# A change to a kernel

A Trainium2 kernel in raw Bass. Each change is traced through the code before it is run; then its result is given, and at the end why.

## The inputs

From the reference program:

~~~python
D_MODEL = 1024
BATCH = 1
SEQ = 512
DEPTH = 1
MIX_WIDTH = D_MODEL
HEAD_DIM = 64
NSA_HEADS = 8
NSA_KV_GROUPS = 2
HEADS_PER_GROUP = NSA_HEADS // NSA_KV_GROUPS
NSA_WIDTH = NSA_HEADS * HEAD_DIM
KV_WIDTH = NSA_KV_GROUPS * HEAD_DIM
CONV_WIDTH = MIX_WIDTH - NSA_WIDTH
CONV_GROUPS = CONV_WIDTH // HEAD_DIM
CONV_K = 3
CMP_STRIDE = 16
CMP_BLOCK = 2 * CMP_STRIDE
CMP_HIDDEN = 128
SLC_BLOCK = 64
SLC_TOPK = 8
WINDOW = 256
Q_BLOCK = 64
FORCE_BONUS = 1.0e4
N_BUCKETS = 32
MAX_DISTANCE = 128
MEM_HEADS = 4
MEM_HEAD_DIM = 64
MEM_WIDTH = MEM_HEADS * MEM_HEAD_DIM
MEM_LEN = 256
FFN_HIDDEN = -(-8 * D_MODEL // (3 * 256)) * 256
RMS_EPS = 1e-6
NEG_INF = -1e30
IN_SIZES = (NSA_WIDTH,) + (KV_WIDTH,) * 6 + (3 * NSA_HEADS,) + (CONV_WIDTH,) * 3
IN_WIDTH = sum(IN_SIZES)
IN_SPLITS = tuple(int(s) for s in np.cumsum(IN_SIZES)[:-1])
CHUNK = 64
LEFT_CHUNKS = 8
A_HEADS = 8
A_HEAD_DIM = 64
A_WIDTH = A_HEADS * A_HEAD_DIM
REL_CLIP = 128
B_HEADS = 4
B_HEAD_DIM = 128
def setup_inputs(seed=0):
    out = dict(first_inputs(seed))
    for name, value in second_inputs(seed + 1).items():
        if name != "x":
            out[name + "_2"] = value
    return out
def setup_inputs(seed=0):
    import zlib
    import numpy as np
    out = dict(_drawn_inputs(seed))
    spreads = {}
    factors = {'b_ada_2': 6.157,
     'norm1_g_2': 8.0,
     'conv_w_2': 4.907,
     'conv_b_2': 64.0,
     'b_igate_2': 64.0,
     'b_fgate_2': 5.329,
     'rel_bias_2': 8.0,
     'mlstm_norm_g_2': 22.005,
     'norm2_g_2': 8.0,
     'final_g_2': 7.875}
    for name, (base, spread) in spreads.items():
        noise = np.random.default_rng([zlib.crc32(name.encode()), seed]).standard_normal(out[name].shape)
        drawn = base * np.exp(spread * noise) if base else spread * noise
        out[name] = __import__('jax').numpy.asarray(drawn.astype(out[name].dtype))
    for name, factor in factors.items():
        out[name] = (out[name] * factor).astype(out[name].dtype)
    return out
~~~

## The kernel

This version passes the check below. Parts that the changes do not touch are left out, as marked.

~~~python
from contextlib import ExitStack
import math
import numpy as np
import concourse.bass as bass
from concourse import mybir
F32 = mybir.dt.float32
F32R = mybir.dt.float32r
U32 = mybir.dt.uint32
ALU = mybir.AluOpType
ACT = mybir.ActivationFunctionType
AX = mybir.AxisListType
P = 128
T = 512
NT = T // P
D = 1024
KD = D // P
NH, HD = 8, 64
# ... lines 18 to 23 left out
RING = 4
ARENA = 28400
PH = 8
TOPK = 16
# ... lines 28 to 39 stand in the diff
BIG = 1e30
QS = -0.125
SMALL = {}
def small_columns():
    at = 0
# ... lines 45 to 75 left out
def weight_stream(i):
# ... lines 77 to 85 left out
    for w in (i["cmp_k_w1"][0], i["cmp_v_w1"][0]):
        one = w.reshape(4, 8, HD, P).transpose(0, 2, 1, 3).reshape(4, HD, 1024)
# ... lines 88 to 108 left out
    ab = np.concatenate([tile_k(i["w_branch_a_2"][0]), tile_k(i["w_branch_b_2"][0])], axis=2)
    for m in range(KD):
        out += [ga[m:m + 1], ab[m:m + 1], gb[m:m + 1]]
    out.append(tile_k(i["w_out_2"][0]))
    out.append(tile_k(i["w_peer_q_2"][0]))
    keys = i["peer_sub_keys_2"][0].reshape(2, 8, P, P)
# ... lines 115 to 121 stand in the diff
KINDS = ("S" * 24 + "R" * 8 + "S" * (8 + 8) + "SSAAA" * 4 + "SSAA" * (KF - 4) + "S" * 24
         + "S" * (8 + 8 + 2 + 4 + 4 + 4) + "SSS" * KD + "S" * (8 + 16) + "RR")
def buckets(n):
    large = 16 + np.floor(np.log(np.maximum(n, 1) / 16) / math.log(8) * 16 + 1e-9).astype(np.int64)
    return np.where(n < 16, n, np.minimum(large, 31))
def spread(table, index, keep):
    out = np.full((table.shape[0],) + index.shape, -BIG, np.float32)
    out[:, keep] = table[:, index[keep]]
    return np.moveaxis(out, 0, 1).reshape(P, -1)
# ... lines 131 to 141 left out
def smalls(i):
# ... lines 143 to 150 left out
    a["w2k"] = np.concatenate([w2k, none, none, w2k], axis=1)
    a["w2v"] = i["cmp_v_w2"][0]
    return np.concatenate([a[n] for n in SMALL], axis=1)
def build(nc, weights, x_in, mem_in, smalls_in, consts_in, sel_in, win_in, cmp_in, band_in, out):
    ctx = ExitStack()
    with ctx:
        def sb(name, shape, dt=F32):
# ... lines 158 to 165 stand in the diff
        h_base = nc.sbuf_base + -nc.sbuf_base % 32
        hT = sb("hT", [P, 2 * KD, T])
        small = sb("small", [P, N_SMALL])
        const = sb("const", [P, N_CONST])
        sq = sb("sq", [P, 2, T])
        rms = sb("rms", [P, T])
        full = sb("full", [P, T])
        rstd = sb("rstd", [P, T])
        mod = sb("mod", [P, 48])
# ... lines 175 to 181 stand in the diff
            assert first + n <= ARENA, (first, dims)
            v = arena[:, first:first + n]
            names = " ".join("abcd"[:len(dims)])
            return v if len(dims) == 1 else v.rearrange(
                f"p ({names}) -> p {names}", **{"abcd"[k]: dims[k] for k in range(len(dims))})
# ... lines 187 to 208 left out
        def split(name, base, first, *dims):
            return nc.alloc_sbuf_tensor_at(name, [P] + list(dims), F32R, offset=base + 4 * first)
        h_split = split("h_split", h_base, 0, 2, KD, T)
# ... lines 212 to 237 left out
        rows = at(26048, 4, T)
# ... lines 239 to 253 left out
        chosen = kept[:, :, 0:3 * P]
        expd = kept[:, :, 3 * P:4 * P]
        s_top = at(16384, 16, TOPK)
        i_topf = at(16640, 16, TOPK)
        best = at(16896, PH, TOPK)
        a_f = at(17024, PH, TOPK)
        b_f = at(17152, PH, TOPK)
        gsum = at(17280, 2, NT, PH)
        i_top = at(17344, 16, TOPK).bitcast(U32)
# ... lines 263 to 279 stand in the diff
        rowmask = const[:, C_ROW:C_ROW + 1]
        def sm(name, k=0, n=1, rows=P):
            a = SMALL[name][0] + k
            return small[0:rows, a:a + n]
# ... lines 284 to 288 left out
        tile_loaded = [sem(f"tile_loaded{n}") for n in range(RING)]
# ... lines 290 to 337 left out
        x3_ready = sem("x3_ready")
# ... lines 339 to 359 left out
        score_out = sem("score_out")
        best_ready = sem("best_ready")
        best_exp = sem("best_exp")
# ... lines 363 to 370 stand in the diff
        g_loaded = [sem("gates_loaded0"), sem("gates_loaded1")]
        w_hi_ready = sem("w_hi_ready")
        w_lo_ready = sem("w_lo_ready")
        expert_done = sem("expert_tile_done")
        gelu_ready = sem("gelu_ready")
        act_stored = [sem(f"act_stored{n}") for n in range(2)]
        act_loaded = [sem(f"act_loaded{n}") for n in range(AS)]
        weighed_ready = sem("weighed_ready")
        p_hi_ready = sem("p_hi_ready")
        p_lo_ready = sem("p_lo_ready")
# ... lines 381 to 428 left out
            return i // NH + 1
        def wait(eng, semaphore, value):
            if not isinstance(value, int) or value > 0:
# ... lines 432 to 442 stand in the diff
                sp.dma_start(ring[:, slot, :], weights[n]).then_inc(tile_loaded[slot], 16)
            sp.wait_ge(x_loaded, 16 * KD)
            for n in range(BEFORE):
# ... lines 446 to 498 stand in the diff
            sp.wait_ge(out_stored, 16 * KD)
        @block.gpsimd
        def _(pool):
            def negate(biases_):
                for b in biases_:
                    v = b.rearrange("p a b -> p (a b)") if len(b.shape) == 3 else b.rearrange("p a b c -> p (a b c)")
                    nc.gpsimd.tensor_scalar(v, v, -1.0, None, ALU.mult).then_inc(bias_negated, 1)
            def add_square(idx, k):
# ... lines 507 to 515 left out
                nc.gpsimd.tensor_tensor(rms[:, :], before, sq[:, n % 2, :], ALU.add).then_inc(sq_summed, 1)
            count = 0
            for n, kind in enumerate(KINDS):
# ... lines 519 to 525 left out
                nc.gpsimd.tensor_tensor(w_split[:, (count - 1) % 2, 1, :], ring[:, n % RING, :],
                                        w_split[:, (count - 1) % 2, 0, :], ALU.subtract).then_inc(w_ready, 1)
                for idx, name in POOLED.items():
# ... lines 529 to 541 stand in the diff
            def link(ins, n=[0]):
                n[0] += 1
                ins.then_inc(act_chain, 1)
                act_e.wait_ge(act_chain, n[0])
            for k in range(KD):
                act_e.dma_start(xT[:, k, :], x_in[k]).then_inc(x_loaded, 16)
# ... lines 548 to 555 left out
            def root(idx, width, free=T):
                act_e.wait_ge(sq_summed, norm_base[idx + 1])
                wait(act_e, normed, plain_norms[idx])
                wait(act_e, low_ready, splits_before(idx))
                a.activation(rms[:, 0:free], bank[7][:, 0:free], ACT.Sqrt, bias=eps[:, 0:1],
                             scale=1.0 / width).then_inc(rms_ready, 1)
            def norm(idx, src, width, free=T, ready=None):
                for k in range(NORMS[idx]):
                    if ready:
                        act_e.wait_ge(*ready(k))
                    square(idx, k, src, free)
                root(idx, width, free)
# ... lines 568 to 798 left out
            for m in range(KD):
                j = first["branch"] + 4 * m
                for g in range(2):
# ... lines 802 to 804 left out
                    wait(act_e, full_ready, split_base["y2"] + m if m else 0)
# ... lines 806 to 809 left out
            for k in range(KD):
                weight_high(first["w_out2"] + k)
                act_e.wait_ge(*taken(first["w_out2"] + k))
                square(9, k, lambda k: xT[:, k, :])
            root(9, D)
            highs(9, h_split, shift=lambda k: mod[:, 24 + k:25 + k])
            for k in range(16):
                take(first["pq"] + k, pq[:, k, :])
            for n in range(4 * NT):
                t, q = divmod(n, 4)
# ... lines 820 to 895 stand in the diff
            chain = [0]
            def link(ins):
                chain[0] += 1
                ins.then_inc(dve_chain, 1)
                dve.wait_ge(dve_chain, chain[0])
# ... lines 901 to 905 left out
            def value(name, k, make, free=T):
                n = split_base[name] + k
                wait(dve, low_ready, n - 1)
                make(k, whole(n)[:, 0:free]).then_inc(full_ready, 1)
            def low(name, k, dst, free=T, shift=None):
                n = split_base[name] + k
                dve.wait_ge(high_ready, n + 1)
                if shift is not None:
                    v.scalar_tensor_tensor(out=dst(1), in0=whole(n)[:, 0:free], scalar=shift(k), in1=dst(0),
                                           op0=ALU.add, op1=ALU.subtract).then_inc(low_ready, 1)
# ... lines 916 to 923 left out
            def norm(idx, src, dst, gain, free=T, shift=None, add=False):
                dve.wait_ge(rms_ready, idx + 1)
                link(v.reciprocal(rstd[:, 0:free], rms[:, 0:free]))
                if idx in split_base:
                    def one(k, out_):
                        return v.scalar_tensor_tensor(out=out_, in0=src(k), scalar=gain(k), in1=rstd[:, 0:free],
                                                      op0=ALU.mult, op1=ALU.mult)
                    split_all(idx, one, dst, free, shift)
                    return
                for k in range(NORMS[idx]):
                    one = v.scalar_tensor_tensor(out=src(k) if add else dst(k), in0=src(k), scalar=gain(k),
                                                 in1=rstd[:, 0:free], op0=ALU.mult, op1=ALU.mult)
                    if add:
                        link(one)
                        v.tensor_tensor(dst(k), dst(k), src(k), ALU.add).then_inc(normed, 1)
                    else:
                        one.then_inc(normed, 1)
            def leave(group, heads, col, where, gate=None, adds=None):
# ... lines 942 to 951 left out
                part = full[:, 0:heads * HD].rearrange("p (h d) -> p h d", h=heads)
# ... lines 953 to 981 left out
            for kv in range(2):
                for half in range(2):
                    one = v.tensor_tensor(placed[:, 2 * kv + half, :].rearrange("p (n j) -> p n j", j=16),
# ... lines 985 to 1123 left out
            for i in range(BH * NT + 1):
# ... lines 1125 to 1142 left out
                if i >= 1 and (i - 1) % NT == NT - 1:
                    h = (i - 1) // NT
                    dve.wait_ge(lpv_done, h + 1)
                    for t in range(NT):
# ... lines 1147 to 1152 left out
                        v.tensor_scalar(hb_tok[:, t, h * P:(h + 1) * P], o[:, 0:P], d, None,
                                        ALU.mult).then_inc(lnum_out, 1)
# ... lines 1155 to 1161 left out
            v.tensor_reduce(den[:, 0:16], hsq.rearrange("p t (h d) -> p (t h) d", h=BH), AX.X, ALU.add).then_inc(hb_sq, 1)
            dve.wait_ge(hb_rms, 1)
            link(v.reciprocal(den[:, 0:16], den[:, 16:32]))
            for n in range(16):
                t, h = divmod(n, BH)
                o = hb_tok[:, t, h * P:(h + 1) * P]
                v.tensor_scalar(o, o, den[:, n:n + 1], None, ALU.mult).then_inc(hb_ready, 1)
# ... lines 1169 to 1173 left out
            for m in range(KD):
                j = first["branch"] + 4 * m
                for g in range(2):
                    dve.wait_ge(evac_act, taken(j + 3 * g)[1])
                    dve.wait_ge(proj_done, j + g + 2)
                    v.tensor_tensor(gate_ab[:, 2 + g, :], bank[bank_of[j + 1 + g]][:, :], gate_ab[:, g, :],
                                    ALU.mult).then_inc(evac_dve, 1)
# ... lines 1181 to 1185 left out
            for k in range(8):
                j = first["w_out2"] + k
                dve.wait_ge(proj_done, j + 1)
                v.scalar_tensor_tensor(out=xT[:, k, :], in0=bank[bank_of[j]][:, :], scalar=mod[:, 16 + k:17 + k],
                                       in1=xT[:, k, :], op0=ALU.mult, op1=ALU.add).then_inc(evac_dve, 1)
            dve.wait_ge(evac_dve, taken(first["w_out2"] + 7)[1])
            norm(9, lambda k: xT[:, k, :], lambda part, k: h_split[:, part, k, :], lambda k: gmod[:, 8 + k:9 + k],
                 shift=lambda k: mod[:, 24 + k:25 + k])
            def each(n, op):
# ... lines 1195 to 1242 stand in the diff
                one = v.tensor_reduce(gsum[:, 0, t, :], by_head(expd[:, t]), AX.X, ALU.add)
# ... lines 1244 to 1299 stand in the diff
        @block.tensor
        def _(pe):
            mm = nc.tensor.matmul
# ... lines 1303 to 1306 left out
            def weight():
                n = tile[0]
                tile[0] += 1
                if KINDS[n] == "R":
                    pe.wait_ge(tile_loaded[n % RING], 16 * (n // RING + 1))
# ... lines 1312 to 1325 left out
            def norm(idx, free=T):
                for k in range(NORMS[idx]):
                    square_sum(idx, k, free)
            def sum_over_partitions(idx):
                pe.wait_ge(sq_summed, norm_base[idx] + KD - 1)
                pe.wait_ge(rms_ready, idx)
                mm(bank[7][:, :], ones, rms[:, :], start=True, stop=True).then_inc(sq_summed, 1)
# ... lines 1333 to 1345 left out
            def products(out_, w, x, start=True, stop=True):
                product(out_, w[0], x[0], start=start, stop=False)
                product(out_, w[0], x[1], start=False, stop=False)
                return product(out_, w[1], x[0], start=False, stop=stop, last=stop)
# ... lines 1350 to 1390 left out
            def attend(u0, g0, units, per, q, k, blocks, head, vals):
                def scores(i):
# ... lines 1393 to 1395 left out
                    mm(bank[S_BANK[u % 4]][:, 0:P * blocks(i)], q(i), k(i), start=True, stop=True).then_inc(qk_done, 1)
# ... lines 1397 to 1414 left out
                for pair in range(units // 2 + 2):
# ... lines 1416 to 1418 left out
                    for half in range(2):
                        if pair >= 2:
                            values(2 * (pair - 2) + half)
                        if 1 <= pair <= units // 2:
# ... lines 1423 to 1431 stand in the diff
                    if c >= 2:
                        pe.wait_ge(free, base + c - 1)
                    for t in range(NT):
                        last = nc.tensor.transpose(bank[2 + c % 2][:, t * P:(t + 1) * P],
                                                   src[:, t, c * P:(c + 1) * P], ident)
# ... lines 1437 to 1443 left out
            for kv in range(2):
                for j in range(32):
# ... lines 1446 to 1448 left out
                    for g in range(2):
                        rows_ = slice(g * HD, (g + 1) * HD)
# ... lines 1451 to 1669 left out
            for t in range(NT):
                for q in range(4):
                    if t:
                        pe.wait_ge(score_out, 4 * (t - 1) + q + 1)
                    for j in range(4 * q, 4 * q + 4):
                        last = product(bank[2 + q][:, (j % 4) * P:(j % 4 + 1) * P], pq[:, j, t * P:(t + 1) * P],
                                       keys[j // 8][:, (j % 8) * P:(j % 8 + 1) * P], start=True, stop=True,
# ... lines 1677 to 1730 stand in the diff
    import concourse.bacc as _bacc
    from concourse import mybir as _mybir
# ... lines 1733 to 1751 left out
~~~

## The check

Each version is built for the chip and then run in the instruction-level simulator with its race detector on. The run must end, and the outputs must be finite and agree with the reference within bounds. A version can fail by a data race, a semaphore race, a deadlock, NaN or inf, wrong values, a read of memory that it has not written, or a refusal by the build. The simulator fills memory that was never written with NaN and refuses most reads of bytes that still belong to an earlier tile.

## Change 1, to the kernel above

~~~diff
--- before.py
+++ after.py
@@ -28,12 +28,17 @@
 NE = 128
 JB = 8
 NB = NE // JB
-CHOICE = 7
-SPREAD = 8
-QUADS = (4, 3, 3, 3, 3, 0, 0, 0)
-TB = T // SPREAD
+CHOICE = 11
+TD = T - P
+ND = NT - 1
+SPREAD = 4
+QUADS = (5, 4, 4, 4, 4, 3, 0, 0)
+TB = TD // SPREAD
 GT = 16
 HOT = 16
+HB = 8
+PICKS = 128
+GR = 7
 AS = 4
 PS = 4
 EPS = 1e-6
@@ -115,7 +120,8 @@
     out.append(keys.transpose(0, 3, 1, 2).reshape(2, P, 1024))
     u = i["peer_u_2"][0].reshape(P, P, KD, P).transpose(1, 3, 2, 0).reshape(P, P, 1024)
     v = i["peer_v_2"][0].reshape(P, P, D).transpose(1, 0, 2)
-    out += [u, v]
+    rows = i["peer_u_2"][0].reshape(P, P, D).transpose(1, 0, 2)
+    out += [u, v, rows]
     return np.concatenate(out, axis=0)
 ADA = [3] * 4 + [2] * (KF - 4)
 ADA_AT = [sum(ADA[:m]) for m in range(KF + 1)]
@@ -158,8 +164,8 @@
             return ctx.enter_context(nc.sbuf_tensor(name, shape, dt))
         def sem(name):
             return ctx.enter_context(nc.semaphore(name))
-        gates_dram = nc.dram_tensor("gates_spread", (NB, P, T, JB), F32, kind="Internal").ap()
-        acts_dram = nc.dram_tensor("expert_acts", (NE, P, T), F32, kind="Internal").ap()
+        gates_dram = nc.dram_tensor("gates_spread", (NB, P, TD, JB), F32, kind="Internal").ap()
+        acts_dram = nc.dram_tensor("expert_acts", (NE, P, TD), F32, kind="Internal").ap()
         ring = sb("ring", [P, RING, D])
         xT = sb("xT", [P, KD, T])
         w_split = sb("weight_split", [P, 2, 2, D], F32R)
@@ -175,7 +181,10 @@
         condT = sb("condT", [P, 8])
         gmod = sb("gmod", [P, 16])
         eps = sb("eps", [P, 2])
+        if (nc.sbuf_base + -nc.sbuf_base % 32) % 64:
+            sb("up_to_a_line", [P, 8])
         arena_base = nc.sbuf_base + -nc.sbuf_base % 32
+        assert arena_base % 64 == 0
         arena = sb("arena", [P, ARENA])
         def at(first, *dims):
             n = int(np.prod(dims))
@@ -263,17 +272,26 @@
         c_top = at(17600, PH, TOPK).bitcast(U32)
         c_hi = at(17728, PH, TOPK).bitcast(U32)
         c_lo = at(17856, PH, TOPK).bitcast(U32)
-        chosenT = at(17984, 3, T)
-        cur = at(19520, 3, TB)
+        chosenT = at(17984, 3, TD)
+        row_of = at(19136, 2, PICKS)
+        row_at = at(19392, 2, PICKS).bitcast(U32)
+        dots = at(19648, PICKS)
+        gate0 = at(19776, PICKS)
+        coef = at(19904, PICKS)
+        gathered_rows = at(21056, GR, D)
         hot1 = at(0, HOT, P)
         hot2 = at(2048, HOT, P)
         stage = at(4096, 2, NB, GT * JB)
-        act = at(19800, 2, T)
-        gblk = at(0, 2, T, JB)
-        act_in = at(8192, AS, T)
-        weighed = at(10240, 2, T)
-        p_split = split("weighted_split", arena_base, 11264, PS, 2, T)
-        bank = [ctx.enter_context(nc.psum_tensor(f"bank{n}", [P, T], F32)) for n in range(8)]
+        act = at(20096, 2, TD)
+        gblk = at(0, 2, TD, JB)
+        act_in = at(8192, AS, TD)
+        weighed = at(10240, 2, TD)
+        p_split = split("weighted_split", arena_base, 11264, PS, 2, TD)
+        peer_tok = at(0, NT, D)
+        bank = [ctx.enter_context(nc.psum_tensor(f"bank{n}", [P, T], F32)) for n in range(6)]
+        wide = ctx.enter_context(nc.psum_tensor("bank6_and_7", [P, 2 * T], F32))
+        bank += [wide[:, 0:T], wide[:, T:2 * T]]
+        OUT_BANK = ((2, 3, 4), (5, 0, 1))
         ident = const[:, C_ID:C_ID + P]
         ones = const[:, C_ONE:C_ONE + P]
         iota = const[:, C_IOTA:C_IOTA + P]
@@ -363,8 +381,17 @@
         chosen_ready = sem("chosen_ready")
         chosen_turned = sem("chosen_turned")
         chosen_out = sem("chosen_out")
-        cur_ready = sem("cur_ready")
-        hot_ready = sem("hot_ready")
+        rows_ready = sem("rows_of_picks_ready")
+        x_rows = sem("x_rows_in_bank")
+        gathered = [sem(f"rows_gathered{n}") for n in range(GR)]
+        gather_used = sem("gathered_rows_used")
+        dots_gelu = sem("dots_gelu")
+        acc_copied = sem("gathered_sum_copied")
+        half_done = sem("first_half_done")
+        peer_copied = sem("peer_out_copied")
+        peer_turned = sem("peer_out_turned")
+        column_ready = sem("one_hot_column_ready")
+        hot_ready = sem("one_hot_batch_ready")
         hot_used = sem("hot_used")
         staged = sem("staged")
         stored = [sem("gates_stored0"), sem("gates_stored1")]
@@ -432,11 +459,33 @@
                 eng.wait_ge(semaphore, value)
         block = ctx.enter_context(nc.Block())
         n_tiles = weights.shape[0]
-        BEFORE = n_tiles - 2 * NE
+        BEFORE = n_tiles - 3 * NE
         assert BEFORE == len(KINDS)
         def freed(n):
             kind = KINDS[n]
             return {"S": w_ready, "R": raw_used, "A": ada_used}[kind], KINDS[:n + 1].count(kind)
+        TOP_DOTS = 60
+        SPREAD_DOTS = (PICKS - TOP_DOTS) // SPREAD
+        FIRST_SPREAD = (CHOICE + 1) * JB
+        AXPY_FROM = 4
+        def dots_by_batch(batch):
+            done, b = divmod(batch, TB // HB)
+            return TOP_DOTS + done * SPREAD_DOTS + -(-(b + 1) * SPREAD_DOTS // (TB // HB))
+        def axpys_by(e):
+            return min(max((e - AXPY_FROM + 1) * 14 // 13, 0), PICKS)
+        def gather_after(j):
+            if j < GR:
+                return 20 + j // 2
+            n = j - GR
+            if n < TOP_DOTS:
+                return 20 + (n + 1) * 5 // 4 + 2
+            if n < PICKS:
+                done, r = divmod(n - TOP_DOTS, SPREAD_DOTS)
+                return FIRST_SPREAD + JB * done + r * 4 // SPREAD_DOTS + 1
+            e = 0
+            while axpys_by(e) < n - PICKS + 1:
+                e += 1
+            return NE + e + 2
         @block.sync
         def _(sp):
             def load(n, slot):
@@ -446,53 +495,39 @@
                 if n >= RING:
                     sp.wait_ge(*freed(n - RING))
                 load(n, n % RING)
-            def tile(e, i=0, used=None):
-                sp.wait_ge(*(used or (w_lo_ready, i * JB + (e - RING + 1))))
-                load(i * JB + (BEFORE + e), (BEFORE + e) % RING)
-            def hidden(e, i=0):
-                sp.wait_ge(gelu_ready, i * JB + (e + 1))
-                sp.dma_start(acts_dram[i * JB + e], act[:, e % 2, :]).then_inc(act_stored[e % 2], 16)
-            def act_back(e, i=0):
-                wait(sp, weighed_ready, i * (2 * JB) + (e - AS + 1))
-                sp.dma_start(act_in[:, e % AS, :], acts_dram[i * (2 * JB) + e]).then_inc(act_loaded[e % AS], 16)
-            def gates(b, i=0):
-                wait(sp, weighed_ready, i * (2 * JB) + (b - 1) * JB)
-                sp.dma_start(gblk[:, b % 2], gates_dram[i * 2 + b]).then_inc(g_loaded[b % 2], 16)
+            def tile(e):
+                sp.wait_ge(*(freed(BEFORE + e - RING) if e < RING else (w_lo_ready, e - RING + 1)))
+                load(BEFORE + e, (BEFORE + e) % RING)
+            def hidden(e):
+                sp.wait_ge(gelu_ready, e + 1)
+                sp.dma_start(acts_dram[e], act[:, e % 2, :]).then_inc(act_stored[e % 2], 16)
+            def act_back(e):
+                wait(sp, weighed_ready, e - AS + 1)
+                sp.dma_start(act_in[:, e % AS, :], acts_dram[e]).then_inc(act_loaded[e % AS], 16)
+            def gates(b):
+                wait(sp, weighed_ready, (b - 1) * JB)
+                sp.dma_start(gblk[:, b % 2], gates_dram[b]).then_inc(g_loaded[b % 2], 16)
             for e in range(RING):
-                tile(e, used=freed(BEFORE + e - RING))
-            with sp.Fori(0, NB - 1) as i:
-                for e in range(JB):
-                    hidden(e, i)
-                    tile(e + RING, i)
-            for e in range(JB):
-                if e == JB - 2:
+                tile(e)
+            for e in range(NE):
+                if e == NE - 2:
                     for n in range(2):
-                        sp.wait_ge(stored[n], 16 * (T // GT // 2))
-                    sp.wait_ge(hot_used, T)
+                        sp.wait_ge(stored[n], 16 * (TD // GT // 2))
+                    sp.wait_ge(hot_used, TD)
                     gates(0)
                     for first_ in range(AS - 1):
                         act_back(first_)
-                hidden(NE - JB + e)
-                tile(NE - JB + e + RING)
+                hidden(e)
+                tile(e + RING)
             for n in range(2):
                 sp.wait_ge(act_stored[n], 16 * (NE // 2))
-            def second(b, i=0, last=False):
-                if not last:
-                    gates(b + 1, i)
-                for j in range(JB):
-                    e = b * JB + j
-                    if not last or j < JB - AS + 1:
-                        act_back(e + AS - 1, i)
-                    if not last or j < JB - RING:
-                        sp.wait_ge(w_lo_ready, i * (2 * JB) + (NE + e + 1))
-                        load(i * (2 * JB) + (BEFORE + NE + RING + e), (BEFORE + e) % RING)
-            second(0)
-            second(1)
-            with sp.Fori(0, NB // 2 - 2) as i:
-                second(2, i)
-                second(3, i)
-            second(NB - 2)
-            second(NB - 1, last=True)
+            for e in range(NE):
+                if e % JB == 0 and e + JB < NE:
+                    gates(e // JB + 1)
+                if e + AS - 1 < NE:
+                    act_back(e + AS - 1)
+                if e + RING < NE:
+                    tile(NE + e + RING)
             for k in range(KD):
                 sp.wait_ge(normed, plain_norms[10] + k + 1)
                 sp.dma_start(out[k], hT[:, k, :]).then_inc(out_stored, 16)
@@ -529,13 +564,25 @@
                     for k in range(1, KD):
                         if tile_of[first[name] + k] + 2 == count:
                             add_square(idx, k)
-            def split_low(e, i=0):
-                pool.wait_ge(w_hi_ready, i * JB + (e + 1))
+            def split_low(e):
+                pool.wait_ge(w_hi_ready, e + 1)
                 nc.gpsimd.tensor_tensor(w_split[:, e % 2, 1, :], ring[:, (BEFORE + e) % RING, :],
                                         w_split[:, e % 2, 0, :], ALU.subtract).then_inc(w_lo_ready, 1)
-            with pool.Fori(0, 2 * NE // JB) as i:
-                for e in range(JB):
-                    split_low(e, i)
+            expert_rows = weights.rearrange("n p d -> (n p) d")
+            def gather(j):
+                if j == 0:
+                    pool.wait_ge(rows_ready, 1)
+                wait(pool, gather_used, j - GR + 1)
+                pick = row_at[:, j // PICKS, j % PICKS:j % PICKS + 1]
+                nc.gpsimd.indirect_dma_start(gathered_rows[:, j % GR, :], None, expert_rows,
+                                             bass.IndirectOffsetOnAxis(ap=pick, axis=0)).then_inc(gathered[j % GR], 16)
+            issued = 0
+            for e in range(2 * NE):
+                split_low(e)
+                while issued < 2 * PICKS and gather_after(issued) <= e:
+                    gather(issued)
+                    issued += 1
+            assert issued == 2 * PICKS
         @block.scalar
         def _(act_e):
             a = nc.scalar
@@ -820,76 +867,67 @@
                 act_e.wait_ge(score_done, n + 1)
                 a.activation(s_all[:, t, 4 * q:4 * q + 4, :], bank[2 + q].rearrange("p (a b) -> p a b", a=4),
                              ACT.Copy).then_inc(score_out, 1)
-            def split_high(e, i=0, step=JB):
+            def split_high(e):
                 n = BEFORE + e
-                act_e.wait_ge(tile_loaded[n % RING], i * (16 * step // RING) + 16 * (n // RING + 1))
-                wait(act_e, expert_done, i * step + (e - 1))
+                act_e.wait_ge(tile_loaded[n % RING], 16 * (n // RING + 1))
+                wait(act_e, expert_done, e - 1)
                 a.activation(w_split[:, e % 2, 0, :], ring[:, n % RING, :], ACT.Copy).then_inc(w_hi_ready, 1)
-            def gelu(e, i=0):
-                act_e.wait_ge(expert_done, i * JB + (e + 1))
-                wait(act_e, act_stored[e % 2], i * (16 * JB // 2) + 16 * (e // 2))
-                a.activation(act[:, e % 2, :], bank[e % 2][:, :], ACT.Gelu_apprx_tanh).then_inc(gelu_ready, 1)
+            def gelu(e):
+                act_e.wait_ge(expert_done, e + 1)
+                wait(act_e, act_stored[e % 2], 16 * (e // 2))
+                a.activation(act[:, e % 2, :], bank[e % 2][:, 0:TD], ACT.Gelu_apprx_tanh).then_inc(gelu_ready, 1)
+            def stage_gates(n):
+                half, q = n // 4 % 2, n % 4
+                act_e.wait_ge(hot_used, 4 * n + 4)
+                if q == 0:
+                    wait(act_e, stored[half], 16 * (n // 8))
+                a.activation(
+                    stage[:, half].rearrange("p b (t j) -> p b t j", t=GT)[:, :, 4 * q:4 * q + 4, :].rearrange(
+                        "p b t j -> p t b j"),
+                    bank[2 + n % 3][:, :].rearrange("p (t b j) -> p t b j", t=4, j=JB), ACT.Copy).then_inc(staged, 1)
+                if q == 3:
+                    act_e.wait_ge(staged, n + 1)
+                    act_e.dma_start(
+                        gates_dram.rearrange("b p t j -> p b (t j)")[:, :, n // 4 * GT * JB:(n // 4 + 1) * GT * JB],
+                        stage[:, half]).then_inc(stored[half], 16)
             act_e.wait_ge(w_used, KINDS.count("S"))
             split_high(0)
             split_high(1)
-            for e in range(JB):
+            for e in range(NE):
                 split_high(e + 2)
                 gelu(e)
-            with act_e.Fori(0, CHOICE - 1) as i:
-                for e in range(JB, 2 * JB):
-                    split_high(e + 2, i)
-                    gelu(e, i)
-            for e in range(CHOICE * JB, (CHOICE + 1) * JB):
-                split_high(e + 2)
-                gelu(e)
-                if e == CHOICE * JB:
+                if e == CHOICE * JB + 2:
                     act_e.wait_ge(best_ready, 1)
                     a.activation(expd, expd, ACT.Exp).then_inc(best_exp, 1)
-            def stage_gates(n, i=0):
-                half, q = n // 4 % 2, n % 4
-                act_e.wait_ge(hot_used, i * (TB) + 4 * n + 4)
-                if q == 0:
-                    wait(act_e, stored[half], i * (16 * TB // GT // 2) + 16 * (n // 8))
-                a.activation(
-                    stage[:, half].rearrange("p b (t j) -> p b t j", t=GT)[:, :, 4 * q:4 * q + 4, :].rearrange(
-                        "p b t j -> p t b j"),
-                    bank[2 + n % 4][:, :].rearrange("p (t b j) -> p t b j", t=4, j=JB), ACT.Copy).then_inc(staged, 1)
-                if q == 3:
-                    act_e.wait_ge(staged, i * (TB // 4) + n + 1)
-                    act_e.dma_start(
-                        gates_dram.rearrange("b p t j -> p b (t j)")[
-                            :, :, bass.ds(i * (TB * JB) + n // 4 * GT * JB, GT * JB)],
-                        stage[:, half]).then_inc(stored[half], 16)
-            def spread_block(i):
-                for j in range(JB):
-                    e = (CHOICE + 1) * JB + j
-                    split_high(e + 2, i)
-                    gelu(e, i)
+                if e >= FIRST_SPREAD:
+                    done, j = divmod(e - FIRST_SPREAD, JB)
                     for n in range(sum(QUADS[:j]), sum(QUADS[:j + 1])):
-                        stage_gates(n, i)
-            spread_block(0)
-            with act_e.Fori(1, SPREAD) as i:
-                spread_block(i)
-            def weighted_high(e, i=0):
-                act_e.wait_ge(weighed_ready, i * (2 * JB) + e + 1)
+                        stage_gates(done * (TB // 4) + n)
+            def weighted_high(e):
+                act_e.wait_ge(weighed_ready, e + 1)
                 if e >= PS:
-                    act_e.wait_ge(expert_done, i * (2 * JB) + NE + e - PS + 1)
+                    act_e.wait_ge(expert_done, NE + e - PS + 1)
                 a.activation(p_split[:, e % PS, 0, :], weighed[:, e % 2, :], ACT.Copy).then_inc(p_hi_ready, 1)
-            def second(b, i=0):
-                for e in range(b * JB, (b + 1) * JB):
-                    if e >= 2:
-                        split_high(NE + e, i, 2 * JB)
-                    if e + 1 < NE:
-                        weighted_high(e + 1, i)
             weighted_high(0)
-            for b in range(2):
-                second(b)
-            with act_e.Fori(0, NB // 2 - 2) as i:
-                second(2, i)
-                second(3, i)
-            for b in range(NB - 2, NB):
-                second(b)
-            norm(10, lambda k: xT[:, k, :], D, ready=lambda k: (x3_ready, min(k + 2, KD)))
+            for e in range(NE):
+                if e >= 2:
+                    split_high(NE + e)
+                if e + 1 < NE:
+                    weighted_high(e + 1)
+                if e == AXPY_FROM - 3:
+                    act_e.wait_ge(gather_used, PICKS)
+                    a.activation(dots, dots, ACT.Gelu_apprx_tanh).then_inc(dots_gelu, 1)
+            act_e.wait_ge(gather_used, 2 * PICKS)
+            a.activation(peer_tok[:, 0, :], wide[:, :], ACT.Copy).then_inc(acc_copied, 1)
+            for c in range(2):
+                if c == 0:
+                    act_e.wait_ge(half_done, 1)
+                else:
+                    act_e.wait_ge(expert_done, 2 * NE)
+                for t in range(ND):
+                    a.activation(peer_tok[:, 1 + t, c * T:(c + 1) * T], bank[OUT_BANK[c][t]][:, :],
+                                 ACT.Copy).then_inc(peer_copied, 1)
+            norm(10, lambda k: xT[:, k, :], D, ready=lambda k: (x3_ready, k + 1))
         @block.vector
         def _(dve):
             v = nc.vector
@@ -1195,48 +1233,86 @@
                 for g in range(n):
                     one = op(g)
                 link(one)
+            def dot(j):
+                if j == 0:
+                    dve.wait_ge(x_rows, 1)
+                dve.wait_ge(gathered[j % GR], 16 * (j // GR + 1))
+                rows_ = gathered_rows[:, j % GR, :]
+                v.tensor_tensor_reduce(rows_, rows_, wide[:, :], 1.0, 0.0, ALU.mult, ALU.add,
+                                       dots[:, j:j + 1]).then_inc(gather_used, 1)
+            dotted = [0]
+            def dots_to(n):
+                while dotted[0] < n:
+                    dot(dotted[0])
+                    dotted[0] += 1
+            def between(t):
+                if t and dotted[0] < TOP_DOTS // ND * t:
+                    dots_to(dotted[0] + 1)
             dve.wait_ge(score_out, 4 * NT)
             for t in range(NT):
                 each(16, lambda g: v.max(s_top[:, g, 0:8], s_all[:, t, g, :]))
+                between(t)
                 each(16, lambda g: v.max_index(i_top[:, g, 0:8], s_top[:, g, 0:8], s_all[:, t, g, :]))
+                between(t)
                 each(16, lambda g: v.match_replace(s_left[:, g, :], s_top[:, g, 0:8], s_all[:, t, g, :], -3.0e38))
+                between(t)
                 each(16, lambda g: v.max(s_top[:, g, 8:16], s_left[:, g, :]))
+                between(t)
                 each(16, lambda g: v.max_index(i_top[:, g, 8:16], s_top[:, g, 8:16], s_left[:, g, :]))
+                between(t)
                 tops = s_top.rearrange("p (h b) k -> p h b k", b=2)
                 shape = [P, PH, TOPK, TOPK]
                 for h in range(PH):
                     one = v.tensor_tensor(cand[:, h], tops[:, h, 0, :].unsqueeze(2).to_broadcast([P, TOPK, TOPK]),
                                           tops[:, h, 1, :].unsqueeze(1).to_broadcast([P, TOPK, TOPK]), ALU.add)
                 link(one)
+                between(t)
                 flat = lambda c, h: c[:, h].rearrange("p a b -> p (a b)")
                 each(PH, lambda h: v.max(best[:, h, 0:8], flat(cand, h)))
+                between(t)
                 each(PH, lambda h: v.max_index(c_top[:, h, 0:8], best[:, h, 0:8], flat(cand, h)))
+                between(t)
                 each(PH, lambda h: v.match_replace(flat(cand_left, h), best[:, h, 0:8], flat(cand, h), -3.0e38))
+                between(t)
                 each(PH, lambda h: v.max(best[:, h, 8:16], flat(cand_left, h)))
+                between(t)
                 each(PH, lambda h: v.max_index(c_top[:, h, 8:16], best[:, h, 8:16], flat(cand_left, h)))
+                between(t)
                 link(v.tensor_tensor(expd[:, t].rearrange("p (h k) -> p h k", h=PH), best,
                                      best[:, :, 0:1].to_broadcast([P, PH, TOPK]), ALU.subtract))
+                between(t)
                 v.tensor_scalar(c_hi, c_top, 4, None, ALU.logical_shift_right)
                 link(v.tensor_scalar(c_lo, c_top, 15, None, ALU.bitwise_and))
                 v.tensor_copy(a_f, c_hi)
                 v.tensor_copy(b_f, c_lo)
                 link(v.tensor_copy(i_topf, i_top))
+                between(t)
                 for half, rank in ((0, a_f), (1, b_f)):
                     for h in range(PH):
                         one = v.tensor_tensor(eqs[:, h], rank[:, h, :].unsqueeze(2).to_broadcast([P, TOPK, TOPK]),
                                               iota[:, 0:TOPK].unsqueeze(1).to_broadcast([P, TOPK, TOPK]), ALU.is_equal)
                     link(one)
+                    between(t)
                     for h in range(PH):
                         one = v.tensor_tensor(eqs[:, h], eqs[:, h],
                                               i_topf[:, 2 * h + half, :].unsqueeze(1).to_broadcast([P, TOPK, TOPK]),
                                               ALU.mult)
                     link(one)
+                    between(t)
                     one = v.tensor_reduce(chosen[:, t, half * P:(half + 1) * P],
                                           eqs.rearrange("p h k a -> p (h k) a"), AX.X, ALU.add)
                     if t == NT - 1 and half:
                         one.then_inc(best_ready, 1)
                     else:
                         link(one)
+                    between(t)
+                if t == 0:
+                    for n, base in enumerate((BEFORE + 2 * NE, BEFORE + NE)):
+                        link(v.tensor_scalar(row_of[:, n, :], chosen[:, 0, P:2 * P], float(P), float(base * P),
+                                             ALU.mult, ALU.add))
+                        link(v.tensor_tensor(row_of[:, n, :], row_of[:, n, :], chosen[:, 0, 0:P], ALU.add))
+                    v.tensor_copy(row_at, row_of).then_inc(rows_ready, 1)
+            dots_to(TOP_DOTS)
             dve.wait_ge(best_exp, 1)
             by_head = lambda a: a.rearrange("p (h k) -> p h k", h=PH)
             for t in range(NT):
@@ -1244,56 +1320,71 @@
             link(one)
             link(v.reciprocal(gsum[:, 1], gsum[:, 0]))
             for t in range(NT):
-                v.tensor_tensor(by_head(chosen[:, t, 2 * P:3 * P]), by_head(expd[:, t]),
-                                gsum[:, 1, t, :].unsqueeze(2).to_broadcast([P, PH, TOPK]),
-                                ALU.mult).then_inc(chosen_ready, 1)
-            for t in range(NT):
+                gates_ = chosen[:, t, 2 * P:3 * P] if t else gate0
+                one = v.tensor_tensor(by_head(gates_), by_head(expd[:, t]),
+                                      gsum[:, 1, t, :].unsqueeze(2).to_broadcast([P, PH, TOPK]), ALU.mult)
+                if t:
+                    one.then_inc(chosen_ready, 1)
+                else:
+                    link(one)
+            v.tensor_copy(bank[5][:, 0:P], iota)
+            for t in range(ND):
                 dve.wait_ge(chosen_turned, t + 1)
                 v.tensor_copy(chosenT[:, :, t * P:(t + 1) * P],
-                              bank[4 + t % 2][:, 0:3 * P].rearrange("p (a b) -> p a b", a=3)).then_inc(chosen_out, 1)
-            dve.wait_ge(chosen_out, NT)
-            def one_hots(i):
-                many = TB
-                wait(dve, hot_ready, i * (2 * many))
-                v.tensor_copy(cur, chosenT[:, :, bass.ds(i * many, many)]).then_inc(cur_ready, 1)
-                dve.wait_ge(cur_ready, i + 1)
-                for t in range(many):
-                    wait(dve, hot_used, i * many + t - HOT + 1)
-                    v.tensor_scalar(hot1[:, t % HOT, :], iota, cur[:, 0, t:t + 1], None,
-                                    ALU.is_equal).then_inc(hot_ready, 1)
-                    v.tensor_scalar(hot2[:, t % HOT, :], iota, cur[:, 1, t:t + 1], cur[:, 2, t:t + 1],
-                                    ALU.is_equal, ALU.mult).then_inc(hot_ready, 1)
-            one_hots(0)
-            with dve.Fori(1, SPREAD) as i:
-                one_hots(i)
-            def weigh(e, i=0):
+                              bank[2 + t][:, 0:3 * P].rearrange("p (a b) -> p a b", a=3)).then_inc(chosen_out, 1)
+            dve.wait_ge(chosen_out, ND)
+            whole_batch = [P, HB, P]
+            places = bank[5][:, 0:P].unsqueeze(1).to_broadcast(whole_batch)
+            for batch in range(TD // HB):
+                slot = slice(batch % 2 * HB, (batch % 2 + 1) * HB)
+                row, column, gate = (chosenT[:, n, batch * HB:(batch + 1) * HB].unsqueeze(2).to_broadcast(whole_batch)
+                                     for n in range(3))
+                wait(dve, hot_used, HB * (batch - 1))
+                wait(dve, hot_ready, batch - 1)
+                v.tensor_tensor(hot2[:, slot, :], places, column, ALU.is_equal).then_inc(column_ready, 1)
+                v.tensor_tensor(hot1[:, slot, :], places, row, ALU.is_equal)
+                dve.wait_ge(column_ready, batch + 1)
+                v.tensor_tensor(hot2[:, slot, :], hot2[:, slot, :], gate, ALU.mult).then_inc(hot_ready, 1)
+                dots_to(dots_by_batch(batch))
+            dots_to(PICKS)
+            def axpy(j):
+                n = PICKS + j
+                dve.wait_ge(gathered[n % GR], 16 * (n // GR + 1))
+                rows_ = gathered_rows[:, n % GR, :]
+                if j == 0:
+                    v.tensor_scalar(wide[:, :], rows_, coef[:, 0:1], None, ALU.mult).then_inc(gather_used, 1)
+                    return
+                dve.wait_ge(gather_used, n)
+                v.scalar_tensor_tensor(out=wide[:, :], in0=rows_, scalar=coef[:, j:j + 1], in1=wide[:, :],
+                                       op0=ALU.mult, op1=ALU.add).then_inc(gather_used, 1)
+            def weigh(e):
                 b, j = divmod(e, JB)
                 if j == 0:
-                    dve.wait_ge(g_loaded[b % 2], i * 16 + 16 * (b // 2 + 1))
-                dve.wait_ge(act_loaded[e % AS], i * (16 * 2 * JB // AS) + 16 * (e // AS + 1))
-                wait(dve, p_lo_ready, i * (2 * JB) + e - 1)
+                    dve.wait_ge(g_loaded[b % 2], 16 * (b // 2 + 1))
+                dve.wait_ge(act_loaded[e % AS], 16 * (e // AS + 1))
+                wait(dve, p_lo_ready, e - 1)
                 v.tensor_tensor(weighed[:, e % 2, :], act_in[:, e % AS, :], gblk[:, b % 2, :, j],
                                 ALU.mult).then_inc(weighed_ready, 1)
-            def weighted_low(e, i=0):
-                dve.wait_ge(p_hi_ready, i * (2 * JB) + e + 1)
+            def weighted_low(e):
+                dve.wait_ge(p_hi_ready, e + 1)
                 v.tensor_tensor(p_split[:, e % PS, 1, :], weighed[:, e % 2, :], p_split[:, e % PS, 0, :],
                                 ALU.subtract).then_inc(p_lo_ready, 1)
-            def second(b, i=0):
-                for e in range(b * JB, (b + 1) * JB):
-                    if e + 1 < NE:
-                        weigh(e + 1, i)
-                    weighted_low(e, i)
             weigh(0)
-            for b in range(2):
-                second(b)
-            with dve.Fori(0, NB // 2 - 2) as i:
-                second(2, i)
-                second(3, i)
-            for b in range(NB - 2, NB):
-                second(b)
-            dve.wait_ge(expert_done, 2 * NE)
-            for k in (7, 0, 1, 2, 3, 4, 5, 6):
-                v.scalar_tensor_tensor(out=xT[:, k, :], in0=bank[k][:, :], scalar=mod[:, 40 + k:41 + k],
+            summed = 0
+            for e in range(NE):
+                if e + 1 < NE:
+                    weigh(e + 1)
+                weighted_low(e)
+                if e == AXPY_FROM - 1:
+                    dve.wait_ge(dots_gelu, 1)
+                    link(v.tensor_tensor(coef, dots, gate0, ALU.mult))
+                while summed < axpys_by(e):
+                    axpy(summed)
+                    summed += 1
+            assert summed == PICKS
+            for k in range(KD):
+                dve.wait_ge(peer_turned, k + 1)
+                v.scalar_tensor_tensor(out=xT[:, k, :], in0=bank[2 + k % 2][:, :], scalar=mod[:, 40 + k:41 + k],
                                        in1=xT[:, k, :], op0=ALU.mult, op1=ALU.add).then_inc(x3_ready, 1)
             dve.wait_ge(x3_ready, KD)
             norm(10, lambda k: xT[:, k, :], lambda k: hT[:, k, :], lambda k: sm("final_g", k))
@@ -1423,9 +1514,9 @@
                             turn_prob(2 * (pair - 1) + half)
             def turn_chosen(t):
                 pe.wait_ge(chosen_ready, t + 1)
-                wait(pe, chosen_out, t - 1)
                 for n in range(3):
-                    last = nc.tensor.transpose(bank[4 + t % 2][:, n * P:(n + 1) * P], chosen[:, t, n * P:(n + 1) * P], ident)
+                    last = nc.tensor.transpose(bank[2 + t][:, n * P:(n + 1) * P],
+                                               chosen[:, 1 + t, n * P:(n + 1) * P], ident)
                 last.then_inc(chosen_turned, 1)
             def turn(count, src, free, base):
                 for c in range(count):
@@ -1677,54 +1768,61 @@
                                        last=(j % 4 == 3))
                     last.then_inc(score_done, 1)
             release(2, raw_used)
-            def up(e, i=0):
-                wait(pe, gelu_ready, i * JB + e - 1)
-                pe.wait_ge(w_lo_ready, i * JB + e + 1)
+            for k in range(KD):
+                for part in range(2):
+                    last = mm(wide[:, k * P:(k + 1) * P], hT[:, part * KD + k, 0:P], ident,
+                              start=(part == 0), stop=(part == 1))
+            last.then_inc(x_rows, 1)
+            def up(e):
+                wait(pe, gelu_ready, e - 1)
+                pe.wait_ge(w_lo_ready, e + 1)
                 for k in range(KD):
                     w = [w_split[:, e % 2, part, k * P:(k + 1) * P] for part in range(2)]
-                    x = [h_split[:, part, k, :] for part in range(2)]
-                    last = products(bank[e % 2][:, :], w, x, k == 0, k == KD - 1)
+                    x = [h_split[:, part, k, P:T] for part in range(2)]
+                    last = products(bank[e % 2][:, 0:TD], w, x, k == 0, k == KD - 1)
                 last.then_inc(expert_done, 1)
-            for e in range(JB):
+            def spread(n):
+                wait(pe, staged, n - 2)
+                if n % (HB // 4) == 0:
+                    pe.wait_ge(hot_ready, n * 4 // HB + 1)
+                for t in range(4 * n, 4 * n + 4):
+                    mm(bank[2 + n % 3][:, (t % 4) * P:(t % 4 + 1) * P], hot1[:, t % HOT, :], hot2[:, t % HOT, :],
+                       start=True, stop=True).then_inc(hot_used, 1)
+            for e in range(NE):
                 up(e)
-            with pe.Fori(0, CHOICE - 1) as i:
-                for e in range(JB, 2 * JB):
-                    up(e, i)
-            for e in range(CHOICE * JB, (CHOICE + 1) * JB):
-                up(e)
-            for t in range(NT):
-                turn_chosen(t)
-            def spread(n, i):
-                wait(pe, staged, i * (TB // 4) + n - 3)
-                for t in range(4 * n, 4 * n + 4):
-                    pe.wait_ge(hot_ready, i * (2 * TB) + 2 * (t + 1))
-                    mm(bank[2 + n % 4][:, (t % 4) * P:(t % 4 + 1) * P], hot1[:, t % HOT, :], hot2[:, t % HOT, :],
-                       start=True, stop=True).then_inc(hot_used, 1)
-            def spread_block(i):
-                for j in range(JB):
-                    up((CHOICE + 1) * JB + j, i)
+                if e == FIRST_SPREAD - 1:
+                    for t in range(ND):
+                        turn_chosen(t)
+                    pe.wait_ge(chosen_out, ND)
+                if e >= FIRST_SPREAD:
+                    done, j = divmod(e - FIRST_SPREAD, JB)
                     for n in range(sum(QUADS[:j]), sum(QUADS[:j + 1])):
-                        spread(n, i)
-            spread_block(0)
-            with pe.Fori(1, SPREAD) as i:
-                spread_block(i)
-            def down(e, i=0):
-                pe.wait_ge(w_lo_ready, i * (2 * JB) + NE + e + 1)
-                pe.wait_ge(p_lo_ready, i * (2 * JB) + e + 1)
-                for k in (2, 3, 4, 5, 6, 7, 0, 1):
-                    if e == 0 and k == 0:
-                        pe.wait_ge(gelu_ready, NE)
-                    last = products(bank[k][:, :], [w_split[:, e % 2, part, k * P:(k + 1) * P] for part in range(2)],
-                                    [p_split[:, e % PS, part, :] for part in range(2)], e == 0, e == NE - 1)
+                        spread(done * (TB // 4) + n)
+            def down(e):
+                pe.wait_ge(w_lo_ready, NE + e + 1)
+                pe.wait_ge(p_lo_ready, e + 1)
+                for c in range(2):
+                    w = [w_split[:, e % 2, part, c * T:(c + 1) * T] for part in range(2)]
+                    for t in range(ND):
+                        if e == 0 and c == 1 and t == 1:
+                            pe.wait_ge(gelu_ready, NE)
+                        p = [p_split[:, e % PS, part, t * P:(t + 1) * P] for part in range(2)]
+                        last = products(bank[OUT_BANK[c][t]][:, :], p, w, e == 0, e == NE - 1)
+                    if e == NE - 1 and c == 0:
+                        last.then_inc(half_done, 1)
                 last.then_inc(expert_done, 1)
-            pe.wait_ge(staged, T // 4)
-            for e in range(2 * JB):
+            pe.wait_ge(staged, TD // 4)
+            for e in range(NE):
                 down(e)
-            with pe.Fori(0, NB // 2 - 2) as i:
-                for e in range(2 * JB, 4 * JB):
-                    down(e, i)
-            for e in range(NE - 2 * JB, NE):
-                down(e)
+            pe.wait_ge(acc_copied, 1)
+            for k in range(KD):
+                if k % 4 == 0:
+                    pe.wait_ge(peer_copied, 3 + 3 * (k // 4))
+                if k >= 2:
+                    pe.wait_ge(x3_ready, k - 1)
+                for t in range(NT):
+                    last = nc.tensor.transpose(bank[2 + k % 2][:, t * P:(t + 1) * P], peer_tok[:, t, k * P:(k + 1) * P], ident)
+                last.then_inc(peer_turned, 1)
             norm(10)
 def kernel(**inputs):
     import numpy as _np
~~~

### Trace

1. Hunks, in order.
- Constants: CHOICE 11, TD 384, ND 3, SPREAD 4, QUADS sums to 24, TB 96, HB 8, PICKS 128, GR 7.
- `weight_stream`: appends `rows`, 128 more tiles.
- DRAM scratch shrinks to TD.
- The arena is aligned to 64 bytes.
- Layout: new `row_of`, `row_at`, `dots`, `gate0`, `coef`, `gathered_rows`, `peer_tok`; `act` moves; banks 6 and 7 become `wide`; `OUT_BANK`.
- New semaphores.
- BEFORE is n_tiles − 384; schedule helpers.
- Sync: loops unrolled.
- GpSimd: 256 indirect gathers.
- ScalarE: staging on banks 2–4, gelu of `dots`, `peer_tok` copies.
- VectorE: `dot`, `row_at`, batched one-hots reading bank 5, `axpy`, final add.
- TensorE: `turn_chosen` on banks 2–4, `x_rows` into `wide`, `down` on `OUT_BANK`, transposes.

2. Arena, in elements. `chosenT` 17984–19136, `row_of` –19392, `row_at` –19648, `dots` –19776, `gate0` –19904, `coef` –20032, `act` 20096–20864, `gathered_rows` 21056–28224 ≤ 28400. `gblk` 0–6144, `act_in` 8192–9728, `weighed` 10240–11008, `p_split` 11264–14336. These are disjoint. The places of `pq`, `keys`, `s_all`, `kept` and `cand` are left out, so overlap with `gathered_rows` is undecided here. PSUM: 6 + 2 = 8 banks.

3. Row indices. Tile n, partition p of `rows` holds expert p·128+n, so the flat row is (base+n)·128+p. `row_of` = second index·128 + base·128 + first index, with base BEFORE+256 for `rows` and BEFORE+128 for `v`. Both halves of `chosen[:, 0]` are linked before the read. `row_at` is published by `rows_ready`, which gather 0 waits for. Values stay far below 2^24.

4. Can gathers and dots deadlock? Gather j waits `gather_used` ≥ j−6. `between` has 12 + 1 + 6 = 19 calls per t ≥ 1, giving 57 dots, and `dots_to(60)` completes them. Gather 59 has n = 52 and is issued after e = 20+66+2 = 88. `best_exp` comes at e = 90 on ScalarE, and `best_ready` needs only gathers up to 55. Gather 66 (n = 59) follows e = 97 and waits for dot 59, done before `best_exp` is awaited. GpSimd stalls on gathers at e ≤ 88 depend on `rows_ready` and on dots, which depend on earlier gathers: no cycle.

5. Spread phase, block 0 (e = 96..103). SPREAD_DOTS = 17, 12 batches a block. `dots_by_batch(0)` = 62, batch 4 → 68, batch 11 → 77. After up(96) TensorE spreads n = 0..4, needing `hot_ready` ≥ 3, so dots to 63: gathers ≤ 62 come at e ≤ 92. After up(97), n = 5..8 need batch 4, so dots to 66: gather 65 (n = 58) follows e = 95. After up(98), n ≤ 12 need batch 6, so dots to 69: gather 68 (n = 61) follows e = 97. `split_low(97)` needs `split_high(97)`, issued at ScalarE trip 95. Gather 67 waits for dot 60, run after batch 0. All are met. In block 1 the first batches need dots to 80; gather 79 (n = 72, r = 12) follows e = 99. The last gather of the first half, 127 (n = 120, done 3, r = 9), follows e = 123, and batch 47 precedes dot 127. The chain stays ahead.

6. One-hot slots. Batch b waits `hot_used` ≥ 8(b−1), so batch b−2's matmuls on that slot are complete. The in-place multiply waits `column_ready`. The `hot1` write has no increment, but the later multiply on the same FIFO queue carries `hot_ready`. Spread n waits `staged` ≥ n−2, freeing bank 2+n%3 from n−3. `pe.wait_ge(chosen_out, ND)` keeps the first spreads off banks 2–4 until VectorE has read them.

7. Bank 5 as `places`. The write `v.tensor_copy(bank[5][:, 0:P], iota)` has no increment. The Trainium skill, "VectorE: DVE Perf Modes", warns that a same-engine read-after-write needs a semaphore or an intervening instruction. Three `chosenT` copies follow, and `dve.wait_ge(chosen_out, ND)` waits for their completion before the first read, which closes it. The earlier ScalarE read of bank 5 is covered by `score_out`. Each one-hot takes one PSUM input, fp32. `down(0)` writes bank 5 after `staged` ≥ 96, which follows `hot_ready` 48.

8. `wide` written by TensorE. Each matmul writes 128 columns of one bank. Group k finishes both parts before group k+1's `start` clears the bank's bits, and data is kept, so the sums stand. `hT` parts 0 and 1 alias `h_split` at `h_base`; the pq products consumed them earlier on this engine. Bank 7 was last read by `root(9)`, upstream of those splits. The last use of bank 6 is left out.

9. `dot`. It waits `x_rows` and the slot's own `gathered` count. It reads one SBUF and one PSUM tensor, the latter spanning two banks, which the Trainium skill, "Advanced Engine Details and Errata", allows on trn2. Output is in place with exact overlap. Whether the builder offers `tensor_tensor_reduce` with this argument order, the Trainium skill does not say. Gelu on `dots` waits `gather_used` ≥ 128; only VectorE increments it, in order. `coef` waits `dots_gelu` and is linked; `gate0` was linked.

10. Axpy schedule. `axpys_by(4)` = 1, and `axpys_by(127)` = min(133, 128) = 128. Gathers 128..134 have n = 121..127 < PICKS and follow e ≤ 124. Gather 135 waits for axpy 0 (e = 4) and follows GpSimd trip 134; axpy 7 runs when (e−3)·14//13 ≥ 8, e = 11. Is trip 134 free of VectorE's e = 11? `split_high(134)` needs `expert_done` ≥ 133, which is down(4), needing `weighted_low(4)`. Last: gather 255 waits for axpy 120; 113·14//13 = 121 gives e = 116, trip 246 ≤ 255. Axpy 127 runs at e = 122. The assertions hold. Axpy 0 overwrites `wide` after the `dots_gelu` wait, hence after all dots.

11. Phase-two buffers over phase-one ones. `gblk[:, 0]` covers `hot1` and part of `hot2`: `hot_used` ≥ 384 is awaited. `stored` reaches 16·12 per half from 24 DMAs. `gblk[:, 1]` covers the rest of `hot2` and `stage[:, 0]`, after those waits. `act_back(0..2)` follows `hidden(125)`, whose gelu waited `act_stored[1]` ≥ 992, and `hidden(124)` likewise for parity 0. `gates(b+1)` waits 8b weighs.

12. Is `peer_tok[:, 0]` (0–1024, inside `gblk[:, 0]`) written too early? The last reader of block 14 is weigh(119), at trip 118. The ScalarE copy follows `weighted_high(127)`, which waited `weighed_ready` ≥ 128. `peer_tok[:, 3]` over `gblk[:, 1]` is covered by the same wait.

13. Output banks. In down(0), banks 0 and 1 follow `gelu_ready` ≥ 128. `half_done` frees banks 2–4 while TensorE writes 5, 0, 1. Transposes into banks 2 and 3 wait `peer_copied` ≥ 3, columns from 512 wait 6, reuse waits `x3_ready` ≥ k−1. `norm(10)` writes bank 7 after `acc_copied`. The `norm(10)` squares wait `x3_ready` k+1, now in k order.

14. Weighing. No printed line yields a certain fault. The riskiest new access is the unsignalled bank 5 write, closed by `dve.wait_ge(chosen_out, ND)`; next is `peer_tok` over `gblk`, closed by `weighed_ready`. Open risks are the unprinted arena neighbours of `gathered_rows`, the number of semaphores, and acceptance of the new instructions. A pass is forecast.

Verdict before the run: it passes the check (chance of passing: 62 in 100).

### Result

The version read memory that it had not written, or went out of bounds.

~~~text
RuntimeError: Attempt to read data for sbuf tensor hT (id: 9) accessed memory that's potentially conflicting with
  - h_split_49 (line 219, 
~~~

## Trying a fix

The message refuses a read of `hT` (id 9) because its bytes conflict with `h_split_49`, allocated at line 219; the rest is cut. `h_split` is placed at `h_base`, the base of `hT`, and has the same extent: 2·KD·T four-byte elements per partition. After `highs(9, h_split, ...)` and VectorE's `norm(9, ...)` write both parts there, the bytes belong to `h_split`. The change's `x_rows` matmuls then read `hT[:, part * KD + k, 0:P]`. The address is right, but the owner is not; step 8 accepted the alias. The repair must read `h_split` and keep the fp32 product with `ident`, so a bitcast of its F32R slice to F32 serves. The other printed late read, the DMA to `out[k]`, follows `norm(10, ...)` rewriting `hT`, and stays.

~~~diff
--- before.py
+++ after.py
@@ -1771,5 +1771,5 @@
             for k in range(KD):
                 for part in range(2):
-                    last = mm(wide[:, k * P:(k + 1) * P], hT[:, part * KD + k, 0:P], ident,
+                    last = mm(wide[:, k * P:(k + 1) * P], h_split[:, part, k, 0:P].bitcast(F32), ident,
                               start=(part == 0), stop=(part == 1))
             last.then_inc(x_rows, 1)
~~~

The matmul now names the tensor that wrote the bytes, at the same addresses and in the same order, so the ownership conflict should end. Both operands stay F32, and no space or semaphore count moves. One risk is that the bitcast slice is refused. The larger one is a second fault in code the run never reached: the gathers, `tensor_tensor_reduce`, or the left-out neighbours of `gathered_rows`. A pass is more likely than not. Chance of passing: 70 in 100.

The patched version passed the check.

The run confirms that the check accepts these bytes under the name `h_split`. The product has the same addresses, values and order as before, so the patch changes only the name and quiets the check. It gives up no overlap and no part of the change. The forecast's worry about the left-out neighbours of `gathered_rows` was a guess that the pass does not bear out. The patched version was not run on a chip.

## Why change 1 failed

The simulator's rule, which the message and the pass of the patch bear out, decides the case: bytes belong to the tensor they were last written through, and most reads under another name, this matmul's among them, are refused. Before the change, `up` read them as `h_split`, and `out[k]` read `hT` only after `norm(10)` rewrote it. By the printed layout a chip would read the same bytes in the failing version and in the patched one (not run on a chip).

The trace in hindsight. Step 8 reached the place and closed it wrongly: "`hT` parts 0 and 1 alias `h_split` at `h_base`; the pq products consumed them earlier on this engine." It tested address and order, and never asked under which name the bytes were last written. The `norm(9, ...)` destination and `up` reading `h_split[:, part, k, P:T]` showed the owner. Step 14 then left this read off its risk list, and its "No printed line yields a certain fault" is false: the faulting read is printed in the diff.

Step 4's count of 19 `between` calls holds: the code has 5 + 1 + 5 + 1 + 1 = 13 before the half loop, and 6 in it. Step 10's `split_high(134)` is the call `split_high(NE + 6)`, and its need of down(4) holds.

To carry over. When a change adds or moves a read or a write of an SBUF tensor that shares its bytes with another, as through `alloc_sbuf_tensor_at`, find for each read the name under which those bytes were last written; the simulator refuses most reads under the other name, a plain matmul's among them, even when address and order are right.
